# A change to a kernel

A Trainium2 kernel in Tile. Each change is traced through the code before it is run; then its result is given, and at the end why.

## The inputs

From the reference program:

~~~python
D_MODEL = 1024
BATCH = 1
SEQ = 256
DEPTH = 2
GRID_W = 64
CTX_LEN = 256
N_MIXERS = 2
S5_H = 16
S5_G = D_MODEL // S5_H
S5_P = 64
DT_MIN, DT_MAX = 1e-3, 1e-1
POOL_WINDOWS = (2, 4, 8, 16)
POOL_G = len(POOL_WINDOWS)
POOL_DG = D_MODEL // POOL_G
N_EXPERTS = 16
N_EXPERT_GROUPS = 4
EXPERTS_PER_GROUP = N_EXPERTS // N_EXPERT_GROUPS
TOP_K = 2
D_FF = 1024
N_S5_LAYERS = (DEPTH + 1) // 2
N_POOL_LAYERS = DEPTH // 2
DN_ALPHA = (2 * DEPTH) ** 0.25
DN_BETA = (8 * DEPTH) ** -0.25
LN_EPS = 1e-5
kernel_name = 'hybrid_s5_pool_moe_dit'
_drawn_inputs = setup_inputs
def setup_inputs(seed: int = 0) -> dict:
    key = jax.random.key(seed)
    ks = jax.random.split(key, 26)
    f32 = jnp.float32
    def nrm(k, shape, s):
        return jax.random.normal(k, shape, f32) * s
    D, G, P, H, E, F = D_MODEL, S5_G, S5_P, S5_H, N_EXPERTS, D_FF
    n_idx = jnp.arange(P, dtype=f32)
    return {
        'x': nrm(ks[0], (BATCH, SEQ, D), 1.0),
        'c': nrm(ks[1], (BATCH, D), 1.0),
        'ctx': nrm(ks[2], (BATCH, CTX_LEN, D), 1.0),
        'c_ctx': nrm(ks[3], (D,), 1.0),
        'mod_w': nrm(ks[4], (DEPTH, D, 6 * D), 0.5 * D ** -0.5),
        'mod_b': nrm(ks[5], (DEPTH, 6 * D), 0.02),
        'ln_g': 1.0 + nrm(ks[6], (DEPTH, 2, D), 0.02),
        'ln_b': nrm(ks[7], (DEPTH, 2, D), 0.02),
        's5_lam_re': -0.5 + nrm(ks[8], (N_S5_LAYERS, 2, G, P), 0.01),
        's5_lam_im': math.pi * n_idx + nrm(ks[9], (N_S5_LAYERS, 2, G, P), 0.01),
        's5_log_dt': jax.random.uniform(ks[10], (N_S5_LAYERS, 2, G), f32, math.log(DT_MIN), math.log(DT_MAX)),
        's5_b_re': nrm(ks[11], (N_S5_LAYERS, 2, G, P, H), (2 * H) ** -0.5),
        's5_b_im': nrm(ks[12], (N_S5_LAYERS, 2, G, P, H), (2 * H) ** -0.5),
        's5_c_re': nrm(ks[13], (N_S5_LAYERS, 2, G, H, P), P ** -0.5),
        's5_c_im': nrm(ks[14], (N_S5_LAYERS, 2, G, H, P), P ** -0.5),
        's5_d': nrm(ks[15], (N_S5_LAYERS, D), 1.0),
        's5_w_val': nrm(ks[16], (N_S5_LAYERS, D, D), DN_BETA * D ** -0.5),
        's5_w_gate': nrm(ks[17], (N_S5_LAYERS, D, D), D ** -0.5),
        'pool_w': nrm(ks[18], (N_POOL_LAYERS, POOL_G, POOL_DG, POOL_DG), DN_BETA * POOL_DG ** -0.5),
        'pool_scale': 1.0 + nrm(ks[19], (N_POOL_LAYERS, D), 0.02),
        'router_w': nrm(ks[20], (D, E), D ** -0.5),
        'router_b': nrm(ks[21], (E,), 0.01),
        'moe_w_gate': nrm(ks[22], (DEPTH, E, D, F), D ** -0.5),
        'moe_w_up': nrm(ks[23], (DEPTH, E, D, F), D ** -0.5),
        'moe_w_down': nrm(ks[24], (DEPTH, E, F, D), DN_BETA * F ** -0.5),
    }
def setup_inputs(seed=0):
    import zlib
    import numpy as np
    out = dict(_drawn_inputs(seed))
    spreads = {}
    factors = {'ctx': 64.0,
     'c_ctx': 64.0,
     'mod_b': 3.007,
     's5_lam_re': 64.0,
     's5_lam_im': 49.224,
     's5_log_dt': 64.0,
     's5_b_re': 64.0,
     's5_b_im': 64.0,
     's5_c_re': 64.0,
     's5_c_im': 64.0,
     's5_w_gate': 3.102,
     'pool_scale': 78.056,
     'router_b': 7.971}
    for name, (base, spread) in spreads.items():
        noise = np.random.default_rng([zlib.crc32(name.encode()), seed]).standard_normal(out[name].shape)
        drawn = base * np.exp(spread * noise) if base else spread * noise
        out[name] = __import__('jax').numpy.asarray(drawn.astype(out[name].dtype))
    for name, factor in factors.items():
        out[name] = (out[name] * factor).astype(out[name].dtype)
    return out
~~~

## The kernel

This version passes the check below. Parts that the changes do not touch are left out, as marked.

~~~python
import math
from contextlib import ExitStack, nullcontext
import numpy as np
import concourse.bass as bass
import concourse.tile as tile
from concourse import mybir
F32 = mybir.dt.float32
I32 = mybir.dt.int32
AF = mybir.ActivationFunctionType
OP = mybir.AluOpType
AX = mybir.AxisListType
PSUM = bass.MemoryType.PSUM
NE = 16
ALPHA = 4.0 ** 0.25
EPS = 1e-5
LAYER = 12 * NE
WINDOWS = (2, 4, 8, 16)
MOD_BUFS = 6
PLAN = ("z1 S5 W0 m W1 m t0 W2 m z0 t1 m l6 S6 t2 m l7 S7 W3 m x0 m r0 r1 r2 r3 g0 "
        "m r4 r5 r6 r7 g1 t3 m u0 x1 m r8 r9 m r10 r11 g2 r12 r13 m r14 r15 g3 u1")
SLOTS = 19
G1, A2, B2, G2, LG0, LB0, LG1, LB1 = range(8)
A1, B1 = 16, 17
CONST = (("ident", 128), ("tri", 128), ("ones", 128), ("iota", 64), ("jlt", 16),
         ("rowmask", 32), ("rowscale", 1), ("fold", 4),
         ("pickl", 131), ("pickc", 131), ("eye16", 16))
COFF = {}
# ... lines 28 to 31 left out
CW, CK = _o, COFF["pickl"][0]
def constants():
    p = np.arange(128)
    c = {}
    c["ident"] = np.eye(128)
    c["tri"] = p[:, None] < p[None, :]
    c["ones"] = np.ones((128, 128))
    c["iota"] = np.broadcast_to(np.arange(64), (128, 64))
    c["jlt"] = np.broadcast_to((np.arange(4)[None, :] < np.arange(4)[:, None]).reshape(16), (128, 16))
    h = p % 16
# ... lines 42 to 46 left out
    c["rowscale"] = np.where(np.isin(p % 32, [LG0, LB0, LG1, LB1, 8 + LG0, 8 + LB0]), ALPHA, 1.0).astype(np.float32)
    rows = [[A2, B2], [A1, B1], [8 + A2, 8 + B2]]
    c["fold"] = np.stack([np.isin(p % 32, t) for t in rows] + [p % 32 != 8 + G1], 1)
    out = np.concatenate([np.asarray(c[n], np.float32).reshape(128, w) for n, w in CONST], 1)
    return np.ascontiguousarray(out)
def pool_matrices():
    def box(n, k):
        t = np.arange(n)
        lo = np.clip(t - k // 2, 0, n)
        hi = np.clip(t + k - k // 2, 0, n)
        m = (t[None, :] >= lo[:, None]) & (t[None, :] < hi[:, None])
        return m / (hi - lo)[:, None]
# ... lines 59 to 65 left out
def layouts(a):
    o = {}
    A = lambda n: np.asarray(a[n])
    x, ctx = A("x")[0], A("ctx")[0]
    xr = x.reshape(32, 8, 64, 16)
    xu = np.concatenate([t[:, ::-1].transpose(1, 3, 2, 0) for t in (ctx.reshape(32, 8, 64, 16), xr)], 3).reshape(128, 8, 512)
    o["xr"] = x.reshape(32, 8, 1024).transpose(1, 0, 2).reshape(2, 128, 1024).transpose(1, 0, 2)
    o["cc"] = np.stack([A("c")[0].reshape(8, 128).T, A("c_ctx").reshape(8, 128).T], 1)
    par = lambda v: v.reshape(2, 2, 16, 2, 64).transpose(3, 4, 1, 0, 2).reshape(128, 64)
    ld = np.broadcast_to(A("s5_log_dt")[0][:, :, None], (2, 64, 64))
    o["lam"] = np.stack([par(A("s5_lam_re")[0]), par(A("s5_lam_im")[0]), par(ld)], 1)
    mat = lambda names, order: np.stack([A(n)[0].reshape(order[0]).transpose(order[1]) for n in names], 1)
    bb = mat(("s5_b_re", "s5_b_im"), ((2, 8, 4, 2, 64, 16), (3, 4, 1, 0, 2, 5))).reshape(2, 2, 64, 8, 128)
    cm = mat(("s5_c_re", "s5_c_im"), ((2, 8, 4, 2, 16, 64), (3, 5, 1, 0, 2, 4))).reshape(2, 2, 64, 8, 128)
    fl = lambda m: m.transpose(0, 2, 3, 1, 4).reshape(128, 8, 256)
    o["pk"] = np.concatenate([xu, fl(bb), fl(cm)], 2).transpose(1, 0, 2)
    o["dq"] = A("s5_d")[0].reshape(8, 128).T
    mw, mb = A("mod_w"), A("mod_b")
    mws, mbs = [], []
    for i in range(2):
        w = mw[i].reshape(8, 128, 6, 1024)
        b = mb[i].reshape(6, 1024)
        if i == 0:
            w, b = w.copy(), b.copy()
            w[:, :, :2] = w[:, :, :2].reshape(8, 128, 2, 64, 16).transpose(0, 1, 2, 4, 3).reshape(8, 128, 2, 1024)
            b[:2] = b[:2].reshape(2, 64, 16).transpose(0, 2, 1).reshape(2, 1024)
        mws.append(w.reshape(8, 128, 3, 2, 4, 256).transpose(2, 0, 1, 4, 3, 5).reshape(3, 8, 128, 2048))
        mbs.append(b.reshape(3, 2, 4, 256).transpose(0, 2, 1, 3).reshape(3, 4, 512))
    o["mw"] = np.stack(mws)
    o["mb"] = np.stack(mbs).reshape(24, 512)
    g, b = A("ln_g"), A("ln_b")
    v = np.zeros((4, 32, 256), np.float32)
    for i in range(2):
        for r, t in ((LG0, g[i, 0]), (LB0, b[i, 0]), (LG1, g[i, 1]), (LB1, b[i, 1])):
            v[:, 8 * i + r] = t.reshape(4, 256)
    for r, t in ((A2, g[0, 0]), (B2, b[0, 0]), (A1, g[0, 1]), (B1, b[0, 1]), (8 + A2, g[1, 0]), (8 + B2, b[1, 0]), (8 + G1, A("pool_scale")[0])):
        v[:, r] = t.reshape(4, 256)
    o["vec"] = v.reshape(128, 256)
    glu = lambda w: w.reshape(2, 8, 4, 16, 4, 256).transpose(4, 1, 3, 0, 2, 5).reshape(4, 128, 2048)
    o["glu"] = np.stack([glu(A("s5_w_gate")[0]), glu(A("s5_w_val")[0])])
    o["pw"] = A("pool_w")[0].reshape(8, 128, 256).transpose(1, 0, 2).reshape(128, 2, 1024)
    o["rw"] = A("router_w").reshape(8, 128, 16).transpose(1, 0, 2)
    o["rb"] = np.broadcast_to(A("router_b"), (128, 16))
    o["wg"], o["wu"], o["wd"] = A("moe_w_gate"), A("moe_w_up"), A("moe_w_down")
    o["cst"] = constants()
    o["qm"] = pool_matrices()
    return {k: np.ascontiguousarray(v) for k, v in o.items()}
class Kernel:
    def __init__(s, tc, d, out):
        s.tc, s.nc, s.d, s.out = tc, tc.nc, d, out
    def pool(s, name, bufs=1, **kw):
        return s.stack.enter_context(s.tc.tile_pool(name=name, bufs=bufs, **kw))
    def t2(s, name):
        return s.work.tile([128, 512], F32, tag="t2", name=name, bufs=13)
    def slab(s, name):
        s.nslab += 1
        return s.big.tile([128, 2, 1024], F32, tag=f"big{s.nslab % SLOTS}", name=name)
    def bank(s, tag="m"):
        return s.ps.tile([128, 512], F32, tag=tag, name="ps_" + tag, bufs=2 if tag == "m" else 1)
    def run(s):
        nc, tc = s.nc, s.tc
        with ExitStack() as s.stack:
            s.keep = s.pool("keep")
            s.ps = s.pool("ps", space=PSUM)
            s.small()
            with ExitStack() as st:
                s.mixer_s5(st)
            s.accp = s.pool("accp", space=PSUM)
            s.work = s.pool("work", reuse_waits="tile")
            s.big = s.pool("big", reuse_waits="tile")
            s.nslab = s.nload = 0
            s.W = []
# ... lines 138 to 143 left out
    def small(s):
        nc = s.nc
        s.cst = s.keep.tile([128, CK], F32, name="cst")
        s.C = {n: s.cst[:, a:b] for n, (a, b) in COFF.items() if b <= CK}
        s.vec = [s.keep.tile([128, 256], F32, name=f"vec{i}") for i in range(2)]
        s.cond = [s.keep.tile([128, 8, 32], F32, name=f"cond{i}") for i in range(2)]
        s.shift = s.keep.tile([128, 256], F32, name="shift")
        s.rw = s.keep.tile([128, 8, 16], F32, name="rw")
        s.rb = s.keep.tile([128, 16], F32, name="rb")
    def mod_setup(s):
        nc = s.nc
        for i, t in enumerate(s.cond):
            nc.scalar.activation(t[:, :, 0:16], s.cc[:, 0, :, None].to_broadcast([128, 8, 16]), AF.Silu)
            nc.scalar.activation(t[:, :, 16:32], s.cc[:, 1 - i, :, None].to_broadcast([128, 8, 16]), AF.Silu)
    def mod_step(s, i, p, k):
        nc = s.nc
        w = s.mod_tiles(s.d["mw"][i, p, k])
        def go(ps):
            for q in range(4):
                c = 4 * (3 * i + p) + q
                if k == 0:
                    nc.tensor.matmul(ps[32 * q:32 * q + 32], s.C["ident"][0:24, c:c + 1].to_broadcast([24, 32]), s.mb, start=True, stop=False, skip_group_check=True)
                last = nc.tensor.matmul(ps[32 * q:32 * q + 32], s.cond[i][:, k, :], w[q], start=False, stop=k == 7, skip_group_check=True)
            return last
        return go
    def mod_halves(s, src):
        w = []
        for h in range(2):
            t = s.mp.tile([128, 1024], F32, tag="mw", name="mw", bufs=MOD_BUFS)
            s.fetch(t, src[:, 1024 * h:1024 * h + 1024])
            w += [t[:, 0:512], t[:, 512:1024]]
        return w
    def mod_big(s, src):
        t = s.slab("mod").rearrange("p a b -> p (a b)")
        s.nc.sync.dma_start(t, src)
        return [t[:, 512 * q:512 * q + 512] for q in range(4)]
# ... lines 180 to 195 left out
    def fetch(s, dst, src):
        with s.behind(s.fetched):
            s.fetched = s.nc.sync.dma_start(dst, src)
    def behind(s, ins):
        return nullcontext() if ins is None else s.tc.issue_after(ins.ins)
    def mod_go(s, pe=None, act=None, n=1):
        for _ in range(n):
            try:
                s.mods.send((pe, act))
            except StopIteration:
                return
        return s.mod_last
    def mod_start(s):
        nc = s.nc
        nc.scalar.dma_start(s.vec[0], s.d["vec"])
        nc.scalar.dma_start(s.rw, s.d["rw"])
        nc.scalar.dma_start(s.rb, s.d["rb"])
        nc.gpsimd.tensor_scalar(s.vec[0], s.vec[0], s.C["rowscale"], None, op0=OP.mult)
        nc.gpsimd.tensor_copy(s.vec[1], s.vec[0])
    def mod_fold(s, i, p, ps, act):
        A, P = s.nc.scalar, s.nc.gpsimd
        vec, m, t = s.vec[i], [ps[:, 0:256], ps[:, 256:512]], s.mod_vec()
        with s.behind(act):
            def put(row, v):
                A.activation(t[:, 0], v, AF.Copy, scale=s.C["rowmask"][:, row:row + 1])
                return t[:, 0], OP.add
            def fold(v, j, bias=1.0):
                A.activation(t[:, 1], v, AF.Identity, scale=j, bias=bias)
                return t[:, 1], OP.mult
# ... lines 225 to 233 left out
    def spread(s, row, n, tag="m", ps=None):
        ps = s.bank(tag) if ps is None else ps
        for q in range(2):
            r = 32 * (2 * n + q) + row
            s.nc.tensor.matmul(ps[:, q * 256:(q + 1) * 256], s.C["ident"][:, r:r + 1].to_broadcast([128, 128]), s.vec[row >= 8], start=True, stop=True)
        return ps
    def columns(s, rows, name):
        n = len(rows)
        ps = s.bank("m")
        idt = s.C["ident"].rearrange("p (q r) -> p q r", r=32)
        for half in range(2):
            s.nc.tensor.matmul(ps[:, half * 4 * n:(half + 1) * 4 * n], s.vec[rows[0] >= 8][:, half * 128:(half + 1) * 128], idt[:, :, rows[0]:rows[0] + n], start=True, stop=True)
        t = s.work.tile([128, n, 8], F32, tag=name, name=name)
        s.nc.vector.tensor_copy(t.rearrange("p v (q h) -> p h q v", h=2), ps[:, 0:8 * n].rearrange("p (h q v) -> p h q v", h=2, q=4))
        return t
    def exp(s, T, out, x):
        v = s.nc.vector
        xc, t, r, q = T("e0"), T("e1"), T("e2"), T("e3")
        ti = s.tp.tile([128, 64], I32, tag="ei", name="ei")
# ... lines 253 to 270 left out
        rest, src = 2 * math.pi, x
# ... lines 272 to 278 left out
        def horner(o, cf):
            v.tensor_scalar(o, z, cf[0], None, op0=OP.mult)
            for c in cf[1:]:
                v.scalar_tensor_tensor(o, o, c, z, op0=OP.add, op1=OP.mult)
# ... lines 283 to 290 left out
    def mixer_s5(s, st):
        nc, tc, C = s.nc, s.tc, s.C
        v, P = nc.vector, nc.gpsimd
        p1, pe, pf, s.mp, pu = [st.enter_context(tc.tile_pool(name="s5" + n, bufs=1)) for n in "aefmu"]
        lam = p1.tile([128, 3, 64], F32, name="lam")
        s.fetched = nc.sync.dma_start(lam, s.d["lam"])
        s.cc = p1.tile([128, 2, 8], F32, name="cc")
        nc.scalar.dma_start(s.cc, s.d["cc"])
        S = p1.tile([128, 64, 2, 2, 2, 16], F32, name="S")
        dq = p1.tile([128, 8], F32, name="dq")
        coef = p1.tile([128, 5, 2, 2, 2, 32], F32, name="coef")
        dd = p1.tile([128, 8, 16], F32, name="dd")
        pw = pe.tile([128, 3, 9, 64], F32, name="pw")
        bz = pe.tile([128, 6, 2, 2, 4, 2, 16], F32, name="bz")
        nc.gpsimd.memset(bz, 0.0)
        sel = pe.tile([128, 2, 2, 64], F32, name="sel")
        U = pu.tile([128, 64, 64], F32, name="U")
        s.mod_setup()
        s.mod_tiles = s.mod_halves
        s.mod_vec = lambda: s.mp.tile([128, 2, 256], F32, tag="mv", name="mv")
        pr = ExitStack()
        pc = pr.enter_context(tc.tile_pool(name="s5r", bufs=1, side="right"))
        G = pc.tile([128, 3, 9, 64], F32, name="G")
        px = pr.enter_context(tc.tile_pool(name="s5x", space=PSUM, bufs=2))
        pd = st.enter_context(tc.tile_pool(name="s5d", bufs=1, space=bass.MemoryType.DRAM))
        st2 = ExitStack()
        p0 = st2.enter_context(tc.tile_pool(name="s5t", bufs=1, side="right"))
        s.tp = p0
        s.mb = p1.tile([24, 512], F32, name="mb")
        nc.scalar.dma_start(s.mb, s.d["mb"])
        nc.scalar.dma_start(s.cst, s.d["cst"][:, 0:CK])
        cst = pe.tile([128, CW - CK], F32, name="cst5")
        nc.scalar.dma_start(cst, s.d["cst"][:, CK:])
        C.update({n: cst[:, a - CK:b - CK] for n, (a, b) in COFF.items() if a >= CK})
        def part(ch):
            s.fetch(U[:, 8 * ch:8 * ch + 8].rearrange("p g c -> p (g c)"), s.d["pk"][ch][:, 0:512])
            t = pc.tile([128, 256], F32, tag="pb", name="pb", bufs=3)
            s.fetch(t, s.d["pk"][ch][:, 512:768])
            return t
        def second(ch):
            t = pe.tile([128, 256], F32, tag="pl", name="pl", bufs=5)
            s.fetch(t, s.d["pk"][ch][:, 768:1024])
            return t
# ... lines 334 to 342 left out
        T = lambda n: p0.tile([128, 64], F32, tag="t_" + n, name="t_" + n)
# ... lines 344 to 355 left out
        def big(tag, w):
            t = p0.tile([128, 9 * 64], F32, tag=tag, name=tag)
            return t[:, 0:w * 64].rearrange("p (a b) -> p a b", b=64)
        def cmul(orr, oi, a, b, w):
            x1, x2 = big("c0", w), big("c1", w)
            v.tensor_tensor(x1, a[0], b[0], OP.mult)
            v.tensor_tensor(x2, a[1], b[1], OP.mult)
            y1, y2 = big("c2", w), big("c3", w)
            v.tensor_tensor(y1, a[0], b[1], OP.mult)
            v.tensor_tensor(y2, a[1], b[0], OP.mult)
            v.tensor_tensor(orr, x1, x2, OP.subtract)
            v.tensor_tensor(oi, y1, y2, OP.add)
# ... lines 368 to 372 left out
        den, nr, fr, fi, t2 = T("den"), T("nr"), T("fr"), T("fi"), T("t2")
# ... lines 374 to 391 left out
        p2 = pr.enter_context(tc.tile_pool(name="s5b", bufs=1, side="right", reuse_waits="tile"))
        def factor(i, r, im):
            r, im = [x.rearrange("p (f c) -> p f c", f=2) for x in (r, im)]
            P.tensor_copy(coef[:, i, :, 0], r[:, :, None].to_broadcast([128, 2, 2, 32]))
            P.tensor_copy(coef[:, i, :, 1, 0], im)
            P.tensor_scalar(coef[:, i, :, 1, 1], im, -1.0, None, op0=OP.mult)
# ... lines 398 to 411 left out
        sh = [128, 4, 9, 16]
        sh2 = [128, 4, 8, 16]
        def cols(ch, d):
            c = 32 * (ch // 4) + 16 * d + 4 * (ch % 4)
            return slice(c, c + 4)
        def modulated(ch):
            uc = U[:, 8 * ch:8 * ch + 8, 0:32]
            v.tensor_tensor(uc, uc, sel[:, 0, 1, 8 * ch:8 * ch + 8, None].to_broadcast([128, 8, 32]), OP.mult)
            v.tensor_tensor(uc, uc, sel[:, 0, 0, 8 * ch:8 * ch + 8, None].to_broadcast([128, 8, 32]), OP.add)
            for g in range(8 * ch, 8 * ch + 8):
                nc.scalar.activation(U[:, g, 32:64], U[:, g, 32:64], AF.Identity, bias=sel[:, 1, 0, g:g + 1], scale=sel[:, 1, 1, g:g + 1])
        def states(hf):
            Sf = S.rearrange("p t f r d g -> p t f (r d g)")[:, :, hf]
            for i in range(5):
# ... lines 426 to 429 left out
                for a in range(0, n, 4):
                    m = min(n, 4)
                    tr = p1.tile([128, 4, 2, 64], F32, tag="tr", name="tr", bufs=2)[:, 0:m]
# ... lines 433 to 440 left out
            for t in range(31, 62):
                pq = p1.tile([128, 2, 2, 32], F32, tag=f"pq{hf}", name="pq")
# ... lines 443 to 449 left out
        def fill(ch):
            if ch > 4:
                next(scans[0])
        def added(ch, pk):
            hf, g0 = ch // 4, 4 * (ch % 4)
            bb = pk.rearrange("p (r d g h) -> p r d g h", r=2, d=2, g=4)
            x2 = pc.tile([128, 2, 2, 4, 16], F32, tag="xb", name="xb", bufs=2)
            v.tensor_tensor(x2[:, 0], bb[:, 0], bb[:, 1], OP.add)
            v.tensor_tensor(x2[:, 1], bb[:, 1], bb[:, 0], OP.subtract)
            for d in range(2):
                col = cols(ch, d)
                def gs(r):
                    a = G[:, r, :, col] if d == 0 else G[:, r, ::-1, col]
                    return a.rearrange("p s g -> p g s")[:, :, :, None].to_broadcast(sh)
                wide = lambda t: t[:, :, None, :].to_broadcast(sh)
                k1 = p2.tile(sh, F32, tag="k1", name="k1", bufs=2)
                w1 = p2.tile([128, 2] + sh[1:], F32, tag="w1", name="w1", bufs=2)
# ... lines 467 to 479 left out
                sp = px.tile([128, 512], F32, tag="sp", name="sp")
                for r in range(2):
                    tp = px.tile([128, 512], F32, tag="tp", name="tp") if r else s.bank("m")
                    for g in range(4):
                        nc.tensor.transpose(tp[:, g * 128:(g + 1) * 128], w1[:, r, g, 1 - d:9 - d].rearrange("p s h -> p (s h)"), C["ident"])
                    wt = p2.tile([128, 512], F32, tag="w1t", name="w1t", bufs=4)
# ... lines 486 to 501 left out
        def factors(ch, pk):
            cm = pk.rearrange("p (r d g h) -> p r d g h", r=2, d=2, g=4)
            x2 = pe.tile([128, 2, 2, 4, 16], F32, tag="xc", name="xc")
            P.tensor_tensor(x2[:, 0], cm[:, 0], cm[:, 1], OP.subtract)
            P.tensor_tensor(x2[:, 1], cm[:, 0], cm[:, 1], OP.add)
            if ch == 0:
                w = s.keep.tile([128, 2, 2] + sh2[1:], F32, tag="xh", name="w2_0")
            else:
                w = (pf if ch < 4 else pu if ch < 6 else p3).tile([128, 2, 2] + sh2[1:], F32, name=f"w2_{ch}")
            w2.append(w)
            for d in range(2):
                e = P
                col = cols(ch, d)
                def as_(r):
                    a = pw[:, r, 0:8, col] if d == 0 else pw[:, r, 7::-1, col]
                    return a.rearrange("p s g -> p g s")[:, :, :, None].to_broadcast(sh2)
                wide = lambda t: t[:, :, None, :].to_broadcast(sh2)
                k1 = pe.tile(sh2, F32, tag="q1", name="q1")
# ... lines 520 to 524 left out
        def lags(ch):
# ... lines 526 to 534 left out
                nc.tensor.matmul(kp[32 * g:32 * g + 32, 112:128], C["ident"][:, 32 * g:32 * g + 32], dd[:, ch], start=False, stop=True, skip_group_check=True)
            ka = pe.tile([128, 240], F32, tag="ka", name="ka", bufs=2)
            kas.append((nc.scalar.copy(ka, kp[:, 0:240]), ka))
            return last
        def spill(ch, act=None):
            dst = kd[ch // 2][ch % 2]
            if act is None:
                s.fetch(dst, kas[ch][1])
            else:
                with s.behind(act):
                    nc.scalar.dma_start(dst, kas[ch][1])
        def windows(qt):
            t = p3.tile([128, 16, 128], F32, tag="tz", name="tz", bufs=2)
            for i in range(8):
                s.fetch(t[16 * i:16 * i + 16], kd[qt][:, :, 16 * i:16 * i + 128].rearrange("c (g h) x -> h (c g) x", h=16))
            tz.append(t)
        def within(qt):
            for g in range(16):
                q, mq = g % 4, 4 * qt + g // 4
                last = nc.tensor.matmul(y[qt][32 * q:32 * q + 32, (mq % 4) * 128:(mq % 4 + 1) * 128], U[:, 16 * qt + g, 32:64], tz[qt][:, g], start=mq % 4 == 0, stop=False, skip_group_check=True)
            return last
        tz, kas = [], []
        kd = [pd.tile([2, 128, 240], F32, name=f"kd{qt}") for qt in range(4)]
        modulated(0)
        for ch in range(8):
# ... lines 560 to 572 left out
            if ch < 5:
                if ch == 0:
                    a8 = [pw[:, 0, 8], pw[:, 1, 8]]
                else:
                    sq = p1.tile([128, 8, 64], F32, tag="tr", name="sq", bufs=2)
# ... lines 578 to 585 left out
        yp = st.enter_context(tc.tile_pool(name="s5y", bufs=1, space=PSUM))
        y = [yp.tile([128, 512], F32, name=f"y{i}") for i in range(4)]
        p3 = st.enter_context(tc.tile_pool(name="s5c", bufs=1, side="right", reuse_waits="tile"))
        X = [S.rearrange("p t f r d g -> p (t f r d g)")[:, 0:2048].rearrange("p (m k) -> p m k", k=32), U[:, :, 0:32]]
        def cleared(d):
            for g2 in range(2):
                rows = slice(64 * g2, 64 * g2 + 64)
                x = X[d][rows, 32 - 32 * g2:64 - 32 * g2].rearrange("p m (a b) -> p m a b", a=2)
                act = nc.scalar.copy(x, bz[rows, 0, 0, 0, 0, 1 - g2][:, None, None].to_broadcast([64, 32, 2, 16]))
            return act
        def collected(hf, d, t0, t1, e):
            for g2 in range(2):
                rows = slice(64 * g2, 64 * g2 + 64)
                x = X[d][rows, 32 * g2:32 * g2 + 32].rearrange("p c (r g) -> p c r g", r=2)
                x = (x[:, ::-1] if d else x)[:, t0:t1]
                ins = (nc.scalar.copy if e else v.tensor_copy)(x, S[rows, 31 + t0:31 + t1, hf, :, d])
            return ins
        def readout(mq):
            for d in range(2):
                for r in range(2):
                    for h in range(2):
                        gp = 2 * mq + h
                        k = 16 * r + gp % 16
                        last = nc.tensor.matmul(y[mq // 4][64 * h:64 * h + 64, (mq % 4) * 128:(mq % 4 + 1) * 128], X[d][:, :, k],
                                                w2[gp // 4][:, d, r, gp % 4].rearrange("p s h -> p (s h)"), start=False, stop=d == 1 and r == 1, skip_group_check=True)
            return last
        def gelu(b):
            return nc.scalar.activation(yg[:, :, 4 * b:4 * b + 4].rearrange("p j m h -> p m j h"), y[b].rearrange("p (m j h) -> p m j h", m=4, j=8), AF.Gelu_apprx_tanh)
        def turned(hf):
            for q in range(4):
                rows = slice(32 * q, 32 * q + 32)
                p = s.bank("m")[:, 0:256]
                for j in range(8):
                    nc.tensor.transpose(p[:, 32 * j:32 * j + 32], yg[rows, j, 8 * hf:8 * hf + 8].rearrange("p m h -> p (m h)"), C["ident"][rows, 32 * q:32 * q + 32])
                (nc.scalar.copy if q % 2 else v.tensor_copy)(s.yT[:, 4 * hf + q], p)
# ... lines 621 to 627 left out
        yg = p3.tile([128, 8, 16, 16], F32, tag="tz", name="yg", bufs=2)
        s.yT = s.keep.tile([128, 8, 256], F32, tag="xh", name="yT")
# ... lines 630 to 649 left out
    def glu(s):
# ... lines 651 to 658 left out
        for tb in range(2):
# ... lines 660 to 668 left out
        for tb in range(2):
# ... lines 670 to 685 left out
        with s.behind(act):
            nc.scalar.activation(s.work.tile([1, 1], F32, tag="rs0", name="rs")[0:1], s.C["ones"][0:1, 0:1], AF.Sqrt)
# ... lines 688 to 690 left out
    def gauge(s, tb, after=None):
        nc, work, v = s.nc, s.work, s.nc.vector
        st = work.tile([128, 2, 6], F32, tag=f"st{tb}", name="st")
        mv = work.tile([128, 2], F32, tag=f"mv{tb}", name="mv")
        rs = work.tile([128, 1], F32, tag=f"rs{tb}", name="rs")
# ... lines 696 to 703 left out
    def norm(s):
        nc, work, v = s.nc, s.work, s.nc.vector
        s.xh = s.keep.tile([128, 2, 1024], F32, tag="xh", name="xh")
        nm = work.tile([128, 1], F32, tag="nm", name="nm")
        m, rs = s.gauge(0)
        v.scalar_tensor_tensor(nm, m, -1.0, rs, op0=OP.mult, op1=OP.mult)
        for n in range(2):
            cols = slice(n * 512, (n + 1) * 512)
            nc.scalar.activation(s.xh[:, 0, cols], s.part(0, n), AF.Identity, bias=nm, scale=rs)
        m, rs = s.gauge(1)
        for n in range(2):
            cols = slice(n * 512, (n + 1) * 512)
            v.tensor_scalar(s.xh[:, 1, cols], s.part(1, n), m, rs, op0=OP.subtract, op1=OP.mult)
    def scales(s, row):
        return [s.spread(row, n, t) for n, t in enumerate("gu")]
    def quarters(s):
        s.acc = [[s.accp.tile([128, 512], F32, tag=f"acc{tb}{n}", name="acc") for n in range(2)] for tb in range(2)]
        s.part = lambda tb, n: s.acc[tb][n]
    def accumulate(s, row):
        s.quarters()
        for tb in range(2):
            for q in range(4):
                r = 32 * q + row
                s.nc.tensor.matmul(s.acc[tb][q // 2][:, (q % 2) * 256:(q % 2 + 1) * 256], s.C["ident"][:, r:r + 1].to_broadcast([128, 128]), s.vec[row >= 8], start=q % 2 == 0, stop=False, skip_group_check=True)
    def residual(s, row):
        for n in range(2):
            a = s.spread(row, n)
            for tb in range(2):
                x = s.t2("x")
                s.nc.vector.tensor_tensor(x, s.xh[:, tb, n * 512:(n + 1) * 512], a, OP.mult)
                s.nc.tensor.matmul(s.acc[tb][n], s.C["ident"], x, start=False, stop=False, skip_group_check=True)
    def finish_prepare(s):
        t = s.slab("fab")
        s.fab = [t[:, i, n * 512:(n + 1) * 512] for i in range(2) for n in range(2)]
        for i, row in enumerate((LG1, LB1)):
            for n, ps in enumerate(s.scales(8 + row)):
                s.nc.scalar.copy(s.fab[2 * i + n], ps)
    def finish(s):
        nc, v, P = s.nc, s.nc.vector, s.nc.gpsimd
        a, b = s.fab[:2], s.fab[2:]
        o = s.out.rearrange("(c b j) d -> b j c d", b=2, j=4)
        out = s.keep.tile([128, 2, 1024], F32, tag="xh", name="out")
        cols = [slice(n * 512, (n + 1) * 512) for n in range(2)]
        g0 = s.gauge(0)
        nm = s.work.tile([128, 1], F32, tag="nm", name="nm")
# ... lines 749 to 760 left out
        for tb, n in ((0, 0), (1, 0), (0, 1), (1, 1)):
# ... lines 762 to 794 left out
        for tb in range(2):
# ... lines 796 to 801 left out
    def load(s, upto):
        while s.nload < min(upto, 2 * LAYER + 2):
            n = s.nload
            s.nload += 1
            t = s.slab(f"w{n}")
            s.W.append(t)
            if n == LAYER:
                src = s.d["qm"]
            elif n == LAYER + 1:
                src = s.d["pw"]
            else:
                i, n = (0, n) if n < LAYER else (1, n - LAYER - 2)
                e, k, q = n // 12, n // 4 % 3, n % 4
                src = s.d[("wg", "wu", "wd")[k]][i, e, 256 * q:256 * q + 256].rearrange("(k p) n -> p k n", p=128)
            if s.nload == 2 * LAYER + 2:
                s.nc.sync.dma_start(t[:, 0], src[:, 0])
                t, src = t[:, 1], src[:, 1]
            s.loaded = s.nc.sync.dma_start(t, src)
    def prepare(s, i):
        nc, work = s.nc, s.work
        v = nc.vector
        ab = s.columns([8 * i + A2, 8 * i + B2], f"ab{i}")
        s.AB[i] = ab
        s.rwa = work.tile([128, 9, 16], F32, tag="rwa", name="rwa")
        v.memset(s.rwa[:, 8], 0.0)
        v.tensor_tensor(s.rwa[:, 0:8], s.rw, ab[:, 0, :, None].to_broadcast([128, 8, 16]), OP.mult)
        ps = s.bank("m")
        for k in range(8):
            nc.tensor.matmul(ps[:, 0:16], ab[:, 1, k:k + 1].to_broadcast([128, 128]), s.rw[:, k, :], start=k == 0, stop=k == 7)
        s.rba = work.tile([128, 16], F32, tag="rba", name="rba")
        v.tensor_tensor(s.rba, ps[:, 0:16], s.rb, OP.add)
    def gains(s, i):
        nc, work = s.nc, s.work
        ps = s.bank("m")
        for q in range(4):
            r = 32 * q + 8 * i + G2
            nc.tensor.matmul(ps[64 * (q // 2):64 * (q // 2) + 64, (q % 2) * 256:(q % 2 + 1) * 256], s.C["ident"][:, r:r + 1].to_broadcast([128, 64]), s.vec[i], start=True, stop=True, skip_group_check=True)
        s.gain = work.tile([128, 512], F32, tag="gain", name="gain")
        nc.scalar.copy(s.gain, ps)
        ps = s.bank("m")
        for q in range(4):
            r = 32 * q + 8 * i + G2
            nc.tensor.matmul(ps[32 * q:32 * q + 32, 0:256], s.C["ident"][:, r:r + 1].to_broadcast([128, 32]), s.vec[i], start=True, stop=True, skip_group_check=True)
        s.gain4 = work.tile([128, 256], F32, tag="gain4", name="gain4")
        nc.scalar.copy(s.gain4, ps[:, 0:256])
    def route(s, shift):
        nc, work, C = s.nc, s.work, s.C
        hT = []
        for k in range(8):
            if k % 2 == 0:
                p = s.bank("mmgu"[k // 2])
            for tb in range(2):
                last = nc.tensor.transpose(p[:, (k % 2) * 256 + tb * 128:][:, :128], s.xh[:, tb, k * 128:(k + 1) * 128], C["ident"])
            if k % 2 == 1:
                t = s.t2("hT")
                (nc.vector.tensor_copy if k % 4 == 1 else nc.scalar.copy)(t, p)
                hT.append(t.rearrange("p (k t) -> p k t", k=2))
        lq = s.bank("m")[:, 0:256]
        s.mod_go(last, None, 2)
        for k in range(8):
            q = 32 * (k % 4)
            nc.tensor.matmul(lq[q:q + 32], s.rwa[:, k:k + 2].rearrange("p a b -> p (a b)"), hT[k // 2][:, k % 2], start=k < 4, stop=k >= 4, skip_group_check=True)
        lt = s.t2("lt")[:, 0:256]
        nc.vector.tensor_copy(lt, lq)
        lp = s.bank("m")
        for tb in range(2):
            last = nc.tensor.matmul(lp[:, tb * 16:tb * 16 + 16], lt[:, tb * 128:(tb + 1) * 128], C["rowmask"][:, 0:16], start=True, stop=True)
        with s.behind(last):
            s.accumulate(shift)
        s.mod_go(last, None, 4)
        T = lambda n, shape: work.tile([128] + shape, F32, tag="r_" + n, name="r_" + n)
        v = nc.vector
        l = T("l", [2, 16])
        v.tensor_tensor(l, lp[:, 0:32].rearrange("p (a b) -> p a b", a=2), s.rba[:, None, :].to_broadcast([128, 2, 16]), OP.add)
        mx = T("mx", [2])
        v.tensor_reduce(mx, l, axis=AX.X, op=OP.max)
        v.tensor_tensor(l, l, mx[:, :, None].to_broadcast([128, 2, 16]), OP.subtract)
        ex = T("ex", [2, 16])
        nc.scalar.activation(ex, l, AF.Exp)
# ... lines 881 to 885 left out
        def rank(x, n, nm):
            a = x[:, :, None, :].to_broadcast([128, n, 4, 4])
            b = x[:, :, :, None].to_broadcast([128, n, 4, 4])
            t = work.tile([128, 256], F32, tag="aTb", name="rank")[:, 0:32 * n]
            gt, eq = [t[:, 16 * n * j:16 * n * j + 16 * n].rearrange("p (a i j) -> p a i j", i=4, j=4) for j in range(2)]
            v.tensor_tensor(gt, a, b, OP.is_gt)
            v.tensor_tensor(eq, a, b, OP.is_equal)
            v.tensor_tensor(eq, eq, C["jlt"].rearrange("p (i j) -> p i j", i=4)[:, None].to_broadcast([128, n, 4, 4]), OP.mult)
            v.tensor_tensor(gt, gt, eq, OP.add)
            c = T("c" + nm, [n, 4])
            v.tensor_reduce(c, gt, axis=AX.X, op=OP.add)
            return c
# ... lines 898 to 908 left out
        M = T("M", [8, 4])
        v.tensor_tensor(M, m, bb, OP.mult)
        M2 = M.rearrange("p (a g) b -> p a (g b)", a=2)
        rp = s.bank("m")
        nc.tensor.matmul(rp[:, 0:16], C["tri"], M2[:, 0], start=True, stop=True)
        nc.tensor.matmul(rp[:, 16:32], C["ones"], M2[:, 0], start=True, stop=False)
        nc.tensor.matmul(rp[:, 16:32], C["tri"], M2[:, 1], start=False, stop=True)
        nc.tensor.matmul(rp[:, 32:48], C["ones"], M2[:, 0], start=True, stop=False)
        nc.tensor.matmul(rp[:, 32:48], C["ones"], M2[:, 1], start=False, stop=True)
        s.rm = T("rm", [2, 16])
        v.scalar_tensor_tensor(s.rm.rearrange("p a b -> p (a b)"), rp[:, 0:32], 1.0, M.rearrange("p a b -> p (a b)"), op0=OP.add, op1=OP.mult)
        v.tensor_scalar(s.rm, s.rm, 1.0, None, op0=OP.subtract)
        s.cnt = work.tile([1, 16], I32, tag="cnt", name="cnt")
        v.tensor_copy(s.cnt, rp[0:1, 32:48])
        v.tensor_tensor(ws, ws, bb, OP.mult)
        den = T("den", [2])
# ... lines 925 to 928 left out
    def dispatch(s, p):
        nc, work, C, v = s.nc, s.work, s.C, s.nc.vector
        sh = [128, 2, 2, 64]
        P = work.tile(sh, F32, tag="P", name="P", bufs=2)
        PW = work.tile(sh, F32, tag="PW", name="PW", bufs=2)
        pick = lambda t: t[:, :, 2 * p:2 * p + 2, None].to_broadcast(sh)
        v.tensor_tensor(P, C["iota"][:, None, None, :].to_broadcast(sh), pick(s.rm), OP.is_equal)
        v.tensor_tensor(PW, P, pick(s.Wt), OP.mult)
        XT = []
        for h in range(2):
            xp = s.bank("m").rearrange("p (k t) -> p k t", k=4)
            for k in range(4):
                for tb in range(2):
                    nc.tensor.matmul(xp[:, k], s.xh[:, tb, (4 * h + k) * 128:(4 * h + k + 1) * 128], P[:, tb].rearrange("p e t -> p (e t)"), start=tb == 0, stop=tb == 1)
            t = s.t2("XT").rearrange("p (k t) -> p k t", k=4)
            col = lambda r: s.ab[:, r, 4 * h:4 * h + 4, None].to_broadcast([128, 4, 128])
            v.tensor_tensor(t, xp, col(0), OP.mult)
            v.tensor_tensor(t, t, col(1), OP.add)
            XT.append(t)
        return XT, PW
    def back(s, PW):
        nc = s.nc
        pp = s.bank("m")
        for tb in range(2):
            nc.tensor.transpose(pp[:, tb * 128:(tb + 1) * 128], PW[:, tb].rearrange("p e t -> p (e t)"), s.C["ident"])
        PT = s.work.tile([128, 256], F32, tag="PT", name="PT", bufs=2)
        nc.scalar.copy(PT, pp[:, 0:256])
        return PT
    def product(s, X, w, tag, m):
        g = s.bank(tag)
        c = 8 * m
        for k in range(8):
            for n in range(128 // m):
                s.nc.tensor.matmul(g[m * n:m * n + m, 0:c], X(k), w[k // 2][:, k % 2, n * c:(n + 1) * c], start=k == 0, stop=k == 7)
        return g[:, 0:c]
    def gated(s, X, w, m):
        g = s.product(X, w[0], "g", m)
        sg = s.t2("sg")[:, 0:8 * m]
        s.nc.scalar.activation(sg, g, AF.Silu)
        u = s.product(X, w[1], "u", m)
        a = s.t2("a")[:, 0:8 * m]
        s.nc.vector.tensor_tensor(a, sg, u, OP.mult)
        return a
    def parts(s, t, m):
        n = m // 16
        return lambda k: t[:, (k % n) * 128 + (k // n) * m:(k % n) * 128 + (k // n) * m + m]
    def turn(s, a, m, t=None):
        nc = s.nc
        n = m // 16
        p = s.bank("m")
        for j in range(n):
            nc.tensor.transpose(p[:, j * 128:(j + 1) * 128], a[:, j * 128:(j + 1) * 128], s.C["ident"])
        t = s.t2("aT")[:, 0:8 * m] if t is None else t
        nc.scalar.copy(t, p[:, 0:8 * m])
        return s.parts(t, m)
    def scatter(s, PT, ys, stop):
        for tb in range(2):
            for n in range(2):
                s.nc.tensor.matmul(s.acc[tb][n], PT[:, tb * 128:(tb + 1) * 128], ys[n], start=False, stop=stop, skip_group_check=True)
    def more(s, e, w, base):
        nc, work, C, v = s.nc, s.work, s.C, s.nc.vector
        rm = work.tile([128, 2, 1], F32, tag="rmb", name="rmb")
        v.tensor_scalar(rm, s.rm[:, :, e:e + 1], base, None, op0=OP.subtract)
        sh = [128, 2, 32]
        P = work.tile(sh, F32, tag="Pb", name="Pb")
        PW = work.tile(sh, F32, tag="PWb", name="PWb")
        v.tensor_tensor(P, C["iota"][:, None, 0:32].to_broadcast(sh), rm.to_broadcast(sh), OP.is_equal)
        v.tensor_tensor(PW, P, s.Wt[:, :, e:e + 1].to_broadcast(sh), OP.mult)
        xp = s.bank("m")[:, 0:256].rearrange("p (k t) -> p k t", k=8)
        for k in range(8):
            for tb in range(2):
                nc.tensor.matmul(xp[:, k], s.xh[:, tb, k * 128:(k + 1) * 128], P[:, tb], start=tb == 0, stop=tb == 1)
        XT = s.t2("XTb")[:, 0:256].rearrange("p (k t) -> p k t", k=8)
        v.tensor_tensor(XT, xp, s.ab[:, 0, :, None].to_broadcast([128, 8, 32]), OP.mult)
        v.tensor_tensor(XT, XT, s.ab[:, 1, :, None].to_broadcast([128, 8, 32]), OP.add)
        pp = s.bank("m")
        for tb in range(2):
            nc.tensor.transpose(pp[0:32, tb * 128:(tb + 1) * 128], PW[:, tb], C["ident"])
        nc.scalar.copy(s.PTb, pp[0:32, 0:256])
        return s.gated(lambda k: XT[:, k], w, 32)
    def put(s, X, w):
        y = s.product(X, w, "m", 32)
        ys = [s.t2("ysb")[0:32] for n in range(2)]
        for q in range(4):
            rows = slice(32 * q, 32 * q + 32)
            s.nc.vector.tensor_tensor(ys[q // 2][:, (q % 2) * 256:(q % 2 + 1) * 256], y[rows], s.gain4[rows], OP.mult)
        s.scatter(s.PTb, ys, False)
    def overflow(s, e, w):
        tc, nc = s.tc, s.nc
        with s.behind(s.loaded):
            cnt = nc.values_load(s.cnt[0:1, e:e + 1], min_val=0, max_val=256)
        s.PTb = s.work.tile([32, 256], F32, tag="PTb", name="PTb")
        s.aTb = s.work.tile([128, 256], F32, tag="aTb", name="aTb")
        with tc.If(cnt > 64):
            with tc.If(cnt > 96):
                nc.vector.memset(s.base, 96.0)
                with tc.For_i(0, (cnt - 65) // 32, 1):
                    s.put(s.turn(s.more(e, w, s.base), 32), w[2])
                    nc.vector.tensor_scalar(s.base, s.base, 32.0, None, op0=OP.add)
            s.turn(s.more(e, w, 64.0), 32, s.aTb)
        return cnt
    def rest(s, cnt, w):
        with s.tc.If(cnt > 64):
            s.put(s.parts(s.aTb, 32), w[2])
    def moe(s, i):
        if i == 0:
            s.prepare(i)
        s.ab = s.AB[i]
        s.norm()
        s.route(8 * i + LB0)
        s.base = s.work.tile([128, 1], F32, tag="base", name="base")
        nxt = s.dispatch(0)
        s.gains(i)
        pend = None
        for p in range(NE // 2):
            XT, PW = nxt
            ys = [s.t2("ys") for n in range(2)]
            for h in range(2):
                e = 2 * p + h
                n = i * (LAYER + 2) + 12 * e
                s.load(n + SLOTS)
                w = [s.W[n + 4 * k:n + 4 * k + 4] for k in range(3)]
                if h == 0 and pend:
                    s.scatter(*pend, False)
                cnt = s.overflow(e, w)
                a = s.gated(lambda k: XT[k // 4][:, k % 4, 64 * h:64 * h + 64], w, 64)
                if e == 5:
                    s.residual(8 * i + LG0)
                if e == 7 and i == 0:
                    s.prepare(1)
                    s.pc = s.columns([A1], "pc")
                if h == 1 and p < NE // 2 - 1:
                    nxt = s.dispatch(p + 1)
                t = s.turn(a, 64)
                if h == 0:
                    PT = s.back(PW)
                if i and e == NE - 2:
                    s.finish_prepare()
                y = s.product(t, w[2], "m", 64)
                for m in range(2):
                    s.nc.vector.tensor_tensor(ys[m][64 * h:64 * h + 64], y[64 * m:64 * m + 64], s.gain[64 * m:64 * m + 64], OP.mult)
                s.rest(cnt, w)
            pend = (PT, ys)
        s.scatter(*pend, True)
        if i == 0:
            s.load(LAYER + SLOTS)
def kernel(**inputs):
    import concourse.bacc as bacc
    from concourse.bass_utils import run_bass_kernel_spmd
    nc = bacc.Bacc("TRN2", target_bir_lowering=False, num_devices=1)
    arr = layouts(inputs)
    d = {k: nc.dram_tensor("in_" + k, v.shape, F32, kind="ExternalInput").ap() for k, v in arr.items()}
    out = nc.dram_tensor("out0", (256, 1024), F32, kind="ExternalOutput").ap()
    with tile.TileContext(nc) as tc:
        Kernel(tc, d, out).run()
    r = run_bass_kernel_spmd(nc, [{"in_" + k: v for k, v in arr.items()}], core_ids=[0])
    return r.results[0]["out0"].reshape(1, 256, 1024)
~~~

## The check

Each version is built for the chip and then run in the instruction-level simulator with its race detector on. The run must end, and the outputs must be finite and agree with the reference within bounds. A version can fail by a data race, a semaphore race, a deadlock, NaN or inf, wrong values, a read of memory that it has not written, or a refusal by the build. The simulator fills memory that was never written with NaN and refuses most reads of bytes that still belong to an earlier tile. Tile gives a tile its slot at its first write; tiles of one tag take their slots in the order in which the code first writes them, while other ready work may be reordered; a deadlock over slots is found when the kernel is built.

## Change 1, to the kernel above

~~~diff
--- before.py
+++ after.py
@@ -18,6 +18,7 @@
 MOD_BUFS = 6
 PLAN = ("z1 S5 W0 m W1 m t0 W2 m z0 t1 m l6 S6 t2 m l7 S7 W3 m x0 m r0 r1 r2 r3 g0 "
         "m r4 r5 r6 r7 g1 t3 m u0 x1 m r8 r9 m r10 r11 g2 r12 r13 m r14 r15 g3 u1")
+BRANCH = (mybir.EngineType.PE, mybir.EngineType.Activation, mybir.EngineType.DVE)
 SLOTS = 19
 G1, A2, B2, G2, LG0, LB0, LG1, LB1 = range(8)
 A1, B1 = 16, 17
@@ -985,58 +986,50 @@
         for tb in range(2):
             for n in range(2):
                 s.nc.tensor.matmul(s.acc[tb][n], PT[:, tb * 128:(tb + 1) * 128], ys[n], start=False, stop=stop, skip_group_check=True)
-    def more(s, e, w, base):
+    def more(s, e, w, base, m):
         nc, work, C, v = s.nc, s.work, s.C, s.nc.vector
         rm = work.tile([128, 2, 1], F32, tag="rmb", name="rmb")
-        v.tensor_scalar(rm, s.rm[:, :, e:e + 1], base, None, op0=OP.subtract)
-        sh = [128, 2, 32]
-        P = work.tile(sh, F32, tag="Pb", name="Pb")
-        PW = work.tile(sh, F32, tag="PWb", name="PWb")
-        v.tensor_tensor(P, C["iota"][:, None, 0:32].to_broadcast(sh), rm.to_broadcast(sh), OP.is_equal)
+        v.tensor_scalar(rm, s.rm[:, :, e:e + 1], float(base), None, op0=OP.subtract)
+        sh = [128, 2, m]
+        P = work.tile([128, 2, 64], F32, tag="Pb", name="Pb")[:, :, 0:m]
+        PW = work.tile([128, 2, 64], F32, tag="PWb", name="PWb")[:, :, 0:m]
+        v.tensor_tensor(P, C["iota"][:, None, 0:m].to_broadcast(sh), rm.to_broadcast(sh), OP.is_equal)
         v.tensor_tensor(PW, P, s.Wt[:, :, e:e + 1].to_broadcast(sh), OP.mult)
-        xp = s.bank("m")[:, 0:256].rearrange("p (k t) -> p k t", k=8)
+        xp = s.bank("m")[:, 0:8 * m].rearrange("p (k t) -> p k t", k=8)
         for k in range(8):
             for tb in range(2):
                 nc.tensor.matmul(xp[:, k], s.xh[:, tb, k * 128:(k + 1) * 128], P[:, tb], start=tb == 0, stop=tb == 1)
-        XT = s.t2("XTb")[:, 0:256].rearrange("p (k t) -> p k t", k=8)
-        v.tensor_tensor(XT, xp, s.ab[:, 0, :, None].to_broadcast([128, 8, 32]), OP.mult)
-        v.tensor_tensor(XT, XT, s.ab[:, 1, :, None].to_broadcast([128, 8, 32]), OP.add)
+        XT = s.t2("XTb")[:, 0:8 * m].rearrange("p (k t) -> p k t", k=8)
+        v.tensor_tensor(XT, xp, s.ab[:, 0, :, None].to_broadcast([128, 8, m]), OP.mult)
+        v.tensor_tensor(XT, XT, s.ab[:, 1, :, None].to_broadcast([128, 8, m]), OP.add)
         pp = s.bank("m")
         for tb in range(2):
-            nc.tensor.transpose(pp[0:32, tb * 128:(tb + 1) * 128], PW[:, tb], C["ident"])
-        nc.scalar.copy(s.PTb, pp[0:32, 0:256])
-        return s.gated(lambda k: XT[:, k], w, 32)
-    def put(s, X, w):
-        y = s.product(X, w, "m", 32)
-        ys = [s.t2("ysb")[0:32] for n in range(2)]
-        for q in range(4):
-            rows = slice(32 * q, 32 * q + 32)
-            s.nc.vector.tensor_tensor(ys[q // 2][:, (q % 2) * 256:(q % 2 + 1) * 256], y[rows], s.gain4[rows], OP.mult)
-        s.scatter(s.PTb, ys, False)
-    def overflow(s, e, w):
-        tc, nc = s.tc, s.nc
-        with s.behind(s.loaded):
-            cnt = nc.values_load(s.cnt[0:1, e:e + 1], min_val=0, max_val=256)
-        s.PTb = s.work.tile([32, 256], F32, tag="PTb", name="PTb")
-        s.aTb = s.work.tile([128, 256], F32, tag="aTb", name="aTb")
-        with tc.If(cnt > 64):
-            with tc.If(cnt > 96):
-                nc.vector.memset(s.base, 96.0)
-                with tc.For_i(0, (cnt - 65) // 32, 1):
-                    s.put(s.turn(s.more(e, w, s.base), 32), w[2])
-                    nc.vector.tensor_scalar(s.base, s.base, 32.0, None, op0=OP.add)
-            s.turn(s.more(e, w, 64.0), 32, s.aTb)
-        return cnt
-    def rest(s, cnt, w):
-        with s.tc.If(cnt > 64):
-            s.put(s.parts(s.aTb, 32), w[2])
+            nc.tensor.transpose(pp[0:m, tb * 128:(tb + 1) * 128], PW[:, tb], C["ident"])
+        PT = s.t2("PTb")[0:m, 0:256]
+        nc.scalar.copy(PT, pp[0:m, 0:256])
+        a = s.gated(lambda k: XT[:, k], w, m)
+        y = s.product(s.turn(a, m), w[2], "m", m)
+        ys = [s.t2("ysb")[0:m] for n in range(2)]
+        gain = s.gain if m == 64 else s.gain4
+        for q in range(128 // m):
+            rows, c = slice(m * q, m * q + m), 8 * m * q
+            v.tensor_tensor(ys[c // 512][:, c % 512:c % 512 + 8 * m], y[rows], gain[rows], OP.mult)
+        s.scatter(PT, ys, False)
+    def overflow(s, cnt, e, w):
+        with s.tc.If(cnt > 64, preferred_fallthrough_block=False):
+            s.more(e, w, 64, 32)
+            with s.tc.If(cnt > 96, preferred_fallthrough_block=False):
+                s.more(e, w, 96, 32)
+                with s.tc.If(cnt > 128, preferred_fallthrough_block=False):
+                    s.more(e, w, 128, 64)
+                    s.more(e, w, 192, 64)
     def moe(s, i):
         if i == 0:
             s.prepare(i)
+        nc = s.nc
         s.ab = s.AB[i]
         s.norm()
         s.route(8 * i + LB0)
-        s.base = s.work.tile([128, 1], F32, tag="base", name="base")
         nxt = s.dispatch(0)
         s.gains(i)
         pend = None
@@ -1048,10 +1041,11 @@
                 n = i * (LAYER + 2) + 12 * e
                 s.load(n + SLOTS)
                 w = [s.W[n + 4 * k:n + 4 * k + 4] for k in range(3)]
+                cnt = nc.values_load(s.cnt[0:1, e:e + 1], min_val=0, max_val=256)
                 if h == 0 and pend:
                     s.scatter(*pend, False)
-                cnt = s.overflow(e, w)
                 a = s.gated(lambda k: XT[k // 4][:, k % 4, 64 * h:64 * h + 64], w, 64)
+                s.overflow(cnt, e, w)
                 if e == 5:
                     s.residual(8 * i + LG0)
                 if e == 7 and i == 0:
@@ -1067,7 +1061,6 @@
                 y = s.product(t, w[2], "m", 64)
                 for m in range(2):
                     s.nc.vector.tensor_tensor(ys[m][64 * h:64 * h + 64], y[64 * m:64 * m + 64], s.gain[64 * m:64 * m + 64], OP.mult)
-                s.rest(cnt, w)
             pend = (PT, ys)
         s.scatter(*pend, True)
         if i == 0:
~~~

### Trace

1. The diff, in order.
- Hunk 1: adds the constant `BRANCH`; no printed line uses it.
- Hunk 2a: `more` takes a width `m` (32 or 64) and a constant `base`. `Pb` and `PWb` grow to [128,2,64]. `xp` and `XT` span `8*m` columns. `PT` becomes a `t2` tile. The old `put` is folded in, with `gain` or `gain4`.
- Hunk 2b: `overflow` becomes three nested `If`s with `preferred_fallthrough_block=False`. The `For_i`, `s.base`, `s.PTb`, the persistent `s.aTb` and `rest` go.
- Hunk 2c: `nc = s.nc` in `moe`; the `base` tile goes.
- Hunk 3: `values_load` moves into `moe` without `s.behind(s.loaded)`. `overflow` now follows `gated`.
- Hunk 4: the call to `rest` goes.

2. Is every rank covered once? `s.rm` holds a token's rank within its expert, or -1 where it is not chosen. `dispatch` matches `iota` 0..63. The new calls match `rm - base` against `iota[0:m]`: 64..95, 96..127, 128..191, 192..255.
- cnt=70: the first call alone; ranks 64..69 hit.
- cnt=128: the first two calls; ranks up to 127.
- cnt=129: all four calls; the last matches nothing, so P=0 and PW=0. XT is then `ab[:,1]`, finite, and the scatter adds 0.
- cnt=256: rank 255 is 192+63.
`iota` is 64 wide, so m=64 fits. The ranges tile 0..255 with no gap.

3. Shapes in `more` at m=64, which is new inside a branch. `xp` is 512 columns, one bank, with `xp[:, k]` 64 wide. Each k opens with `start=tb == 0` and closes at tb=1 before k+1 opens. The Trainium skill, "PSUM — Partial Sum Buffer", states that a first matmul clears the written-bits of the bank and leaves the data, so finished k blocks survive. `P[:, tb]` is a contiguous run of m elements at offset 64·tb. The transposes write `pp[0:64, 0:128]` and `pp[0:64, 128:256]`; the copy reads exactly `pp[0:m, 0:256]`. At m=32 the same holds on rows 0..31.

4. Down projection and gains. `product` with m=64 has c=512 and n=0,1, so rows 64n..64n+63 hold output columns 512n onward. In the loop q=0 gives c=0 and `ys[0][:, 0:512]` from rows 0..63. q=1 gives c=512 and `ys[1][:, 0:512]` from rows 64..127. `s.gain` rows 64·(q//2) hold quarters 2·(q//2) and 2·(q//2)+1, which are those same columns. With m=32, c runs 0, 256, 512, 768, giving `ys[0][0:256]`, `ys[0][256:512]`, `ys[1][0:256]`, `ys[1][256:512]`. `gain4` rows 32q hold quarter q. Both `ys` tiles are written over `[0:m, 0:512]` before `scatter` reads them. `y` is in PSUM and the gain in SBUF, one PSUM input. `s.gains(i)` writes both gains before the expert loop.

5. Contraction in `scatter`: `PT[:, tb*128:...]` is [m,128] and `ys[n]` is [m,512], both from partition 0. It accumulates with `start=False` into `s.acc`, which `accumulate` opened over all four banks in `route`. A skipped branch adds nothing, and the last `s.scatter(*pend, True)` still comes after every branch. Only the order of the additions moves.

6. Does tag `m` (2 slots) lock up in `more`? The first writes in order are `xp`, `pp`, the `p` of `turn`, then `y`. `xp` frees after the first XT multiply, and `pp` after the copy to `PT`. `p` can take the slot of `xp`, and `y` that of `pp`; neither release depends on a later tile of tag `m`. Outside the branch no `m` tile is live across it: the main `turn` and `y` come after, and the previous expert's `y` was consumed by its multiplies. In the next call `xp` waits for `p`, freed by the copy in `turn`. No cycle forms.

7. Tags `g` and `u` have one slot each. The main `gated` now precedes the branch. Its `g` frees after the Silu and its `u` after `tensor_tensor(a, sg, u)`, both written before the `If` and independent of it. The inner `gated` therefore gets both banks.

8. Is `t2` (13 slots) enough? Tiles live across the branch:
- h=0: `XT[0]`, `XT[1]` (needed by h=1) and `a`, so 3. The pending pair is consumed by `s.scatter(*pend, False)` before the branch. The new `ys` pair is unwritten and holds no slot.
- h=1: `ys[0]`, `ys[1]` and `a`, so 3. The XT pair has had its last read in the main `gated`, though its release may lag.
One call allocates XTb, PTb, sg, a, aT and two ysb: 7. With 3 outer tiles that is 10, or 12 with a lagging XT pair. All 7 have their last read by that call's `scatter`. The innermost block holds two calls, 14 tiles, so it needs reuse inside the block. XTb and sg of the third call are dead by its `turn`, and the rest after its scatter, so the fourth call waits only on earlier work. The count holds provided finished tiles of an enclosing block are released before the nested block starts; their last readers all precede it in the code.

9. Does `a` survive? It is written before the `If` and read by `s.turn(a, 64)` after it, so it keeps its slot. The inner `turn` makes its own `aT` because `t` is None. Every tile made in a branch is read in that branch only, so a skipped branch leaves no unwritten read.

10. The moved `values_load`. `s.cnt` is written once per layer by `v.tensor_copy(s.cnt, rp[0:1, 32:48])` in `route`, before the loop, and the load reads that tile as a tracked access. The dropped `s.behind` was an issue-order edge after the last weight DMA, with no data behind it. The load still follows `s.load(n + SLOTS)` in the code. Those prefetches wait for slabs of expert e-1 and of e-2's successor slots: slab n+18 reuses the tag of n-1, last read by expert e-1's down product, which lies wholly before this branch. Each `cnt` lives from its load to the `If` of the same expert.

11. Weights in the branch: `w[0..2]` are slabs n..n+11, loaded up to n+19 already. `w[2]` is now read earlier than the main product, still after its DMA, through the tile dependency. The next `s.load` reaches slab n+30, whose tag is that of n+11, and it waits on readers all written before it.

12. Removed blocks. The `For_i` takes its back-edge barrier and the `s.base` update with it; `base` is now an immediate. The second `If` carried `s.aTb` and `s.PTb` across blocks, and nothing crosses now. Tag `aTb` remains for `rank` alone. `rmb`, `Pb` and `PWb` have one slot each. `Pb` frees after the `xp` matmuls and `PWb` after the transposes, before the next call writes them.

13. Space: `Pb` and `PWb` gain 256 bytes each per partition, while `PTb` (1024 bytes) and `base` leave, so the total falls. The definition of `tc.If` is not printed, and the Trainium skill does not say anything on `preferred_fallthrough_block`; the verdict does not rest on it.

14. Weighing. No printed line gives a certain fault. Coverage, shapes and gains agree at both widths. The possible faults are build-side: slot pressure on `t2` under three nested blocks, then the new keyword. The riskiest new access is the fourth call's reuse of `t2` slots in the innermost block while `a` and `ys` stay live. It is closed by `s.scatter(PT, ys, False)` ending each call, against `bufs=13`. The version is forecast to pass.

Verdict before the run: it passes the check (chance of passing: 77 in 100).

### Result

The version deadlocked.

~~~text
DeadlockException: Deadlock detected!
Tile acc_13105 (needed by I-13111, InstMatmult from kernel.py::239) is waiting for a slot of tag 'acc10' of pool 'accp' (bufs=1); all of that tag's slots are held by acc_2903.
Tile acc_13106 (needed by I-13117, InstMatmult from kernel.py::239) is waiting for a slot of tag 'acc11' of pool 'accp' (bufs=1); all of that tag's slots are held by acc_2904.
Tile PW_5443 (needed by I-5445, InstTensorTensor from kernel.py::937) is waiting for a slot of tag 'PW' (without tag= or offset=, a tile's tag is its name) of pool 'work' (bufs=2); all of that tag's slots are held by PW_2985, PW_4194.
Tile P_6709 (needed by I-6711, InstTensorTensor from kernel.py::936) is waiting for a slot of tag 'P' (without tag= or offset=, a tile's tag is its name) of pool 'work' (bufs=2); all of that tag's slots are held by P_4193, P_5442.
Tile XTb_3104 (needed by I-3080, BassTileConditionalBlock from kernel.py::1019) is waiting for a slot of tag 't2' of pool 'work' (bufs=13); only 3 of that tag's slots are held (by XT_2997, XT_3009, a_3078), but this control-flow block can't start until as many are free as its body uses.
Tile w19_3614 (needed by I-3615, InstDMACopy from kernel.py::820) is waiting for a slot of tag 'big17' of pool 'big' (bufs=1); all of that tag's slots are held by w0_2769.
Tile w20_3616 (needed by I-3617, InstDMACopy from kernel.py::820) is waiting for a slot of tag 'big18' of pool 'big' (bufs=1); all of that tag's slots are held by w1_2771.
Tile w21_3618 (needed by I-3619, InstDMACopy from kernel.py::820) is waiting for a slot of tag 'big0' of pool 'big' (bufs=1); all of that tag's slots are held by w2_2773.
Tile w22_3620 (needed by I-3621, InstDMACopy from kernel.py::820) is waiting for a slot of tag 'big1' of pool 'big' (bufs=1); all of that tag's slots are held by w3_2775.
[cut]
~~~

## Trying a fix

The message's `XTb_3104` line is decisive: block I-3080, the outer `If`, cannot start because tag `t2` has 13 slots, `XT_2997`, `XT_3009` and `a_3078` hold 3, and its body uses more than the other 10. The waits on `acc10`, `PW`, `P` and `big17` are later work queued behind it; the list is cut. Each `more` makes 7 `t2` tiles: XTb, PTb, sg, a, aT, two ysb. Four calls make 28, and the block can't start until as many are free as its body uses. The three held tiles are read after the `If`, so nothing releases them. The change put all four calls and `PTb` on `t2` in one block. A repair can bound the body's demand: seven tiles, made once and rewritten by every call, need 7 + 3 = 10. Raising `bufs` would spend space and leave the count unbounded.

~~~diff
--- before.py
+++ after.py
@@ -963,10 +963,10 @@
                 s.nc.tensor.matmul(g[m * n:m * n + m, 0:c], X(k), w[k // 2][:, k % 2, n * c:(n + 1) * c], start=k == 0, stop=k == 7)
         return g[:, 0:c]
-    def gated(s, X, w, m):
+    def gated(s, X, w, m, t=None):
         g = s.product(X, w[0], "g", m)
-        sg = s.t2("sg")[:, 0:8 * m]
+        sg = (s.t2("sg") if t is None else t[0])[:, 0:8 * m]
         s.nc.scalar.activation(sg, g, AF.Silu)
         u = s.product(X, w[1], "u", m)
-        a = s.t2("a")[:, 0:8 * m]
+        a = (s.t2("a") if t is None else t[1])[:, 0:8 * m]
         s.nc.vector.tensor_tensor(a, sg, u, OP.mult)
         return a
@@ -987,5 +987,5 @@
             for n in range(2):
                 s.nc.tensor.matmul(s.acc[tb][n], PT[:, tb * 128:(tb + 1) * 128], ys[n], start=False, stop=stop, skip_group_check=True)
-    def more(s, e, w, base, m):
+    def more(s, e, w, base, m, t):
         nc, work, C, v = s.nc, s.work, s.C, s.nc.vector
         rm = work.tile([128, 2, 1], F32, tag="rmb", name="rmb")
@@ -1000,5 +1000,5 @@
             for tb in range(2):
                 nc.tensor.matmul(xp[:, k], s.xh[:, tb, k * 128:(k + 1) * 128], P[:, tb], start=tb == 0, stop=tb == 1)
-        XT = s.t2("XTb")[:, 0:8 * m].rearrange("p (k t) -> p k t", k=8)
+        XT = t[0][:, 0:8 * m].rearrange("p (k t) -> p k t", k=8)
         v.tensor_tensor(XT, xp, s.ab[:, 0, :, None].to_broadcast([128, 8, m]), OP.mult)
         v.tensor_tensor(XT, XT, s.ab[:, 1, :, None].to_broadcast([128, 8, m]), OP.add)
@@ -1006,9 +1006,9 @@
         for tb in range(2):
             nc.tensor.transpose(pp[0:m, tb * 128:(tb + 1) * 128], PW[:, tb], C["ident"])
-        PT = s.t2("PTb")[0:m, 0:256]
+        PT = t[1][0:m, 0:256]
         nc.scalar.copy(PT, pp[0:m, 0:256])
-        a = s.gated(lambda k: XT[:, k], w, m)
-        y = s.product(s.turn(a, m), w[2], "m", m)
-        ys = [s.t2("ysb")[0:m] for n in range(2)]
+        a = s.gated(lambda k: XT[:, k], w, m, t[2:4])
+        y = s.product(s.turn(a, m, t[4][:, 0:8 * m]), w[2], "m", m)
+        ys = [t[5 + n][0:m] for n in range(2)]
         gain = s.gain if m == 64 else s.gain4
         for q in range(128 // m):
@@ -1018,10 +1018,11 @@
     def overflow(s, cnt, e, w):
         with s.tc.If(cnt > 64, preferred_fallthrough_block=False):
-            s.more(e, w, 64, 32)
+            t = [s.t2(n) for n in ("XTb", "PTb", "sgb", "ab", "aTb", "ysb0", "ysb1")]
+            s.more(e, w, 64, 32, t)
             with s.tc.If(cnt > 96, preferred_fallthrough_block=False):
-                s.more(e, w, 96, 32)
+                s.more(e, w, 96, 32, t)
                 with s.tc.If(cnt > 128, preferred_fallthrough_block=False):
-                    s.more(e, w, 128, 64)
-                    s.more(e, w, 192, 64)
+                    s.more(e, w, 128, 64, t)
+                    s.more(e, w, 192, 64, t)
     def moe(s, i):
         if i == 0:
~~~

The body now uses 7 `t2` slots beside 3 held, 10 of 13, for both halves of a pair. Each call writes every region it reads, at both widths, and tracked accesses order the rewrites after the previous call's reads. No space is added. The new risk is that the seven tiles live across nested `If`s, and a second slot fault may hide behind the cut message; tags `m`, `g` and `u` appear free at entry. The slot arithmetic outweighs these. Chance of passing: 82 in 100.

The patched version passed the check.

The run confirms that seven shared `t2` tiles beside the three held fit the block; it does not show how the block's demand is counted. The patched version was not run on a chip. The patch cures the fault and keeps every part of the change. A later `more` rewrites the same tiles, so its writes wait for the previous call's reads. The words that raising `bufs` would "leave the count unbounded" were wrong: the unpatched body makes 28 tiles, a fixed number. A larger `bufs` was not tried. No other printed branch makes `t2` tiles.

## Why change 1 failed

The rule comes from the message: a conditional block cannot start until as many slots of a tag are free as its body uses. How the body's use is counted is not printed. It is not the plain number of tiles, since the original body makes two `Pb` tiles on one slot and builds.

Before the change the branch made 9 `t2` tiles, 6 in the loop and 3 in the last `more`. At most 4 were held outside it, the XT and `ys` pairs at h=1, so 9 slots were free.

On a chip. The build stops while the instructions are being ordered, so no program exists and nothing reaches a chip.

The trace in hindsight. Step 8 went wrong. Its counts of 3 outer tiles and 7 per call are right. It then said "With 3 outer tiles that is 10" and "the fourth call waits only on earlier work". That assumed that a block takes slots tile by tile, as straight-line code does, and it counted per call instead of over the outermost `If`, which is scheduled as one unit. The patched version makes the per-call count true of the whole block.

Step 12 listed the removed blocks without counting their `t2` use. The old body's 9 tiles plus 4 held outside equal `bufs=13` exactly, which was a reason to recount. Step 14 ranked `t2` pressure first but closed it on step 8.

Two smaller errors: in step 11 the loads issued reach slab n+18, not n+19, and in step 10 the new prefetches reuse expert e-1's tags alone.

To carry over. When a change adds tiles of a shared tag inside a Tile `If`, count every tile of that tag over the whole outermost block, nested blocks included. Where tiles of the tag are written before the block and read after it, keep that count within `bufs` minus those tiles, for instance by making the tiles once in the block and rewriting them in each call. With none held, slots can be reused inside the block, as the one slot of `Pb` was in the original.
